# A change to a kernel

A Trainium2 kernel in Tile. Each change is traced through the code before it is run; then its result is given, and at the end why.

## The inputs

From the reference program:

~~~python
D_MODEL = 1024
BATCH = 1
SEQ = 512
DEPTH = 2
N_MIXERS = 2
SB_HEADS = 16
SB_HEAD_DIM = D_MODEL // SB_HEADS
Q_BLOCK = 128
D_RNN = (D_MODEL * 5) // 4
LRU_BLOCKS = 10
LRU_BLOCK_W = D_RNN // LRU_BLOCKS
CONV_W = 4
LRU_C = 8.0
D_FF = ((8 * D_MODEL // 3 + 127) // 128) * 128
N_SUB = 3
MACARON_W = 0.5
EPS = 1e-6
N_SB_LAYERS = (DEPTH + 1) // 2
N_LRU_LAYERS = DEPTH // 2
HEAD_DIM = 64
ROPE_THETA = 10000.0
RMS_EPS = 1e-6
N_BRANCH = 3
A_HEADS = 6
A_WIDTH = A_HEADS * HEAD_DIM
A_BLOCK = 256
A_TOPK = 3
A_QCHUNK = 32
B_HEADS = 6
B_WIDTH = B_HEADS * HEAD_DIM
B_KV_DIM = HEAD_DIM
B_TOPK = 256
B_IDX_HEADS = 4
B_IDX_DIM = HEAD_DIM
B_QCHUNK = 128
C_GROUPS = ((128, 1), (512, 4), (2048, 16))
C_SLOTS = 4
C_HEADS = C_SLOTS * len(C_GROUPS)
C_WIDTH = C_SLOTS * HEAD_DIM
C_BLOCK = 128
IN_WIDTH = sum(IN_SPLITS)
IN_OFFSETS = tuple(int(o) for o in np.cumsum(IN_SPLITS)[:-1])
_drawn_inputs = setup_inputs
def setup_inputs(seed=0):
    out = dict(first_inputs(seed))
    for name, value in second_inputs(seed + 1).items():
        if name != "x":
            out[name + "_2"] = value
    return out
def setup_inputs(seed=0):
    import zlib
    import numpy as np
    out = dict(_drawn_inputs(seed))
    spreads = {}
    factors = {'lru_b_r': 5.628, 'norm_g_2': 5.272, 'final_norm_g_2': 2.808}
    for name, (base, spread) in spreads.items():
        noise = np.random.default_rng([zlib.crc32(name.encode()), seed]).standard_normal(out[name].shape)
        drawn = base * np.exp(spread * noise) if base else spread * noise
        out[name] = jnp.asarray(drawn.astype(out[name].dtype))
    for name, factor in factors.items():
        out[name] = (out[name] * factor).astype(out[name].dtype)
    return out
~~~

## The kernel

This version passes the check below. Parts that the changes do not touch are left out, as marked.

~~~python
import contextlib
import heapq
import numpy as np
import concourse.bass as bass
from concourse import mybir
import concourse._compat as _compat
def _warn_once_fixed(msg, *args, **kwargs):
    pass
_compat.warn_once_per_call_stack = _warn_once_fixed
_compat.log.warn_once_per_call_stack = _warn_once_fixed
try:
    bass.log.warn_once_per_call_stack = _warn_once_fixed
# ... lines 13 to 18 left out
OP = mybir.AluOpType
S = 512
D = 1024
KD = 8
DFF = 2816
KF = 22
# ... lines 25 to 38 left out
    return np.concatenate([s + ROPE for s in starts])
def _each(br, *names):
    return [f"{n}{br}{m}" for m in range(KD) for n in names]
HYBRID_ORDER = (
    "idx vab aqk0 aqk1 ag0 aqk2 ag1 ag2 cv0 cqk00 cqk01 cg0 cg1 cv1 mg00 br00 mg01 br01 cqk10 mg02 br02 mg03 br03 "
# ... lines 44 to 52 stand in the diff
        gu = [("ffn_w_gu", (l, i), span(128 * f + (DFF if u else 0))) for f in range(KF) for u in (0, 1)]
        n = FIRST[l, i]
        jobs = [("first", gu[:n], KD)]
        jobs += [(f"gu{j}", [gu[j]], KD) for j in range(n, 2 * KF)]
        jobs += [(f"dn{m}", [("ffn_w_down", (l, i), span(128 * m))], KF) for m in range(KD)]
        segs.append((f"ffn{l}{i}", jobs, mods))
    def mod(l, s, j, a, b):
        return ((l, s, j), a, b)
    ffn(0, 0, [mod(0, 0, 2, 0.16, 0.28), mod(0, 1, 1, 0.28, 0.40), mod(0, 1, 0, 0.40, 0.52), mod(0, 1, 2, 0.52, 0.64),
               mod(0, 2, 1, 0.68, 0.78), mod(0, 2, 0, 0.78, 0.88), mod(0, 2, 2, 0.88, 0.98)])
# ... lines 63 to 66 left out
    jobs = [("first", [q(0), k(0), q(1), k(1)], KD)]
    for o in STICK_ORDER:
        n = int(o[-1])
        if o[0] == "v":
            jobs.append((o, [("sb_w_qkv", (0,), span(2 * D + 512 * n, 512))], KD))
        else:
            jobs.append((o, [q(n), k(n)], KD))
    for part, pairs in enumerate(STICK_PARTS):
        jobs += [(f"wo{part}{m}", [("sb_w_o", (0,), span(128 * m))], pairs) for m in range(KD)]
    segs.append(("sb", jobs, []))
# ... lines 77 to 97 left out
    for l in range(2):
        def w(cols):
            return ("w_in_2", (l,), cols)
        jobs = []
        ab = np.concatenate([span(O_AV, 384), span(O_BV, 64), span(O_IW, 4), np.full(60, -1)])
        jobs.append(("idx", [w(ropecols(O_BK, O_IK)), w(ropecols(O_IQ, O_IQ + 64)), w(ropecols(O_IQ + 128, O_IQ + 192))], KD))
        jobs.append(("vab", [w(ab)], KD))
# ... lines 105 to 116 left out
        for br, (name, kt) in enumerate((("w_br_a_2", 3), ("w_br_b_2", 3), ("w_br_c_2", 2))):
            for m in range(KD):
                todo[f"mg{br}{m}"] = [w(span(O_MG + D * br + 128 * m))], KD
                todo[f"br{br}{m}"] = [(name, (l,), span(128 * m))], kt
        for m in range(KD):
            todo[f"out{m}"] = [("w_out_2", (l,), span(128 * m))], KD
# ... lines 123 to 129 stand in the diff
    for name, jobs, _ in segs:
        for job in jobs:
# ... lines 132 to 138 stand in the diff
    return range(job[2]) if isinstance(job[2], int) else job[2]
def layout(segs):
    slots, chunk_span = [], []
    for name, jobs, mods in segs:
        a = len(slots)
        for job in jobs:
            for kt in rows_of(job):
                for arr, ix, cols in job[1]:
                    n = len(cols) // 128
                    assert len(slots) % n == 0, (name, job[0])
                    for j in range(n):
                        slots.append((arr, ix, kt, cols[128 * j:128 * j + 128]))
        chunk_span.append((a / 8, len(slots) / 8))
    while len(slots) % 8:
        slots.append(None)
    entries = []
    at = {}
    for (name, jobs, mods), (a, b) in zip(segs, chunk_span):
        for vec, f0, f1 in mods:
# ... lines 158 to 168 stand in the diff
    entries = entries[:n]
    out = np.zeros((len(entries), 128, 1024), np.float32)
    for i, e in enumerate(entries):
        if e[0] in ("mod", "col"):
            (l, s, j), kt = e[1], e[2]
            c0 = (s * 3 + j) * D
            m = arrays["mod_w"][l]
            if e[0] == "mod":
                out[i] = m[128 * kt:128 * kt + 128, c0:c0 + D]
            else:
                m = m[:, c0 + 128 * kt:c0 + 128 * kt + 128]
                out[i] = m.reshape(KD, 128, 128).transpose(1, 0, 2).reshape(128, 1024)
            continue
        for j, t in enumerate(e[1]):
            if t is None:
                continue
            arr, ix, kt, cols = t
# ... lines 186 to 189 left out
            keep = cols >= 0
            n_ = int(keep.sum())
            if n_ and (cols[:n_] == cols[0] + np.arange(n_)).all():
# ... lines 193 to 203 left out
def pack_vecs(a):
    cols = [a["c"].reshape(-1), a["mod_b"].reshape(-1), a["norm_g"].reshape(-1), a["final_norm_g"].reshape(-1),
# ... lines 206 to 208 left out
def constants():
    p = np.arange(128)[:, None]
    j = np.arange(128)[None, :]
    ident = np.eye(128, dtype=np.float32)
# ... lines 213 to 217 left out
    rc = np.cos(ang[:, f]).T.astype(np.float32)
    rs = (np.sin(ang[:, f]).T * sign).astype(np.float32)
# ... lines 220 to 227 left out
    return {
        "k_ident": ident,
# ... lines 230 to 233 left out
CONST_SHAPES = {"k_ident": (128, 128), "k_rope": (128, 1024), "k_mask": (128, 1152), "k_stick": (128, 512)}
class Gen:
    def __init__(self, it):
        self.it = it
        self.done = False
class Kern:
# ... lines 240 to 246 stand in the diff
    def __init__(self, tc, io, upto=None):
        self.tc, self.nc, self.io = tc, tc.nc, io
        self.upto = upto
        self.vt = 0.0
# ... lines 251 to 255 left out
    def spawn(self, it, delay=0.0):
        g = Gen(it)
        if delay <= 0:
            self.step(g)
        else:
            self.seq += 1
            heapq.heappush(self.heap, (self.vt + delay, self.seq, g))
        return g
# ... lines 264 to 271 left out
    def pump(self):
        while self.heap and self.heap[0][0] <= self.vt:
            _, _, g = heapq.heappop(self.heap)
            self.step(g)
    def drain(self, cond=lambda: False):
        while self.heap and not cond():
            self.vt = max(self.vt, self.heap[0][0])
            _, _, g = heapq.heappop(self.heap)
            self.step(g)
    def need(self, cond):
        self.pump()
        if not cond():
            self.drain(cond)
        assert cond()
    def name(self, base):
        self.uid += 1
        return f"{base}_{self.uid}"
    def t(self, base="t", cols=512, dt=F32):
        return self.arena.tile([128, cols], dt, name=self.name(base), tag="t", bufs=self.NSLOT)
    def wide(self):
        return self.arena.tile([128, 1664], F32R, name=self.name("wide"), tag="wide", bufs=4)
    def tiny(self, base="s", cols=16, dt=F32):
        return self.small.tile([128, cols], dt, name=self.name(base), tag="s", bufs=40)
    def bank(self, tag):
        self.need(lambda: self.live[tag] < self.BANKS[tag])
        self.live[tag] += 1
        return self.psum.tile([128, 512], F32, name=self.name(tag), tag=tag, bufs=self.BANKS[tag])
    def get(self, tag):
        me = object()
        line = self.lines[tag]
        line.append(me)
        while line[0] is not me or self.live[tag] >= self.BANKS[tag]:
            yield 0.2
        line.pop(0)
        return self.bank(tag)
    def rel(self, tag, n=1):
        self.live[tag] -= n
    def mm(self, out, lhsT, rhs, start, stop, cost=None):
        if cost is None:
            n = 1
            for x in rhs.shape[1:]:
                n *= x
            cost = max(0.119, n * 0.00042)
            if lhsT.dtype == F32:
                cost = max(0.23, n * 0.00168)
        self.nc.tensor.matmul(out, lhsT, rhs, start=start, stop=stop, skip_group_check=True)
        self.vt += cost
    def transpose(self, out, in_):
        self.nc.tensor.transpose(out, in_, self.ident[:in_.shape[0], :in_.shape[0]])
        self.vt += 0.119
    def split(self, src, base="h", engine=None):
        h = self.t(base + "H", dt=F32R)
        self.nc.scalar.copy(h, src)
        l = self.t(base + "L", dt=F32R)
        (engine or self.nc.vector).tensor_tensor(l, src, h.bitcast(F32), OP.subtract)
        return h, l
    def stream_init(self, entries):
        self.entries = entries
        self.e_dma = 0
        self.e_conv = 0
        self.raws = {}
        self.parts = {}
# ... lines 334 to 340 stand in the diff
        self.pool_low = 0.0
        self.pool_credit = 0.0
    def stream_dma(self):
# ... lines 344 to 353 stand in the diff
                self.in_ring += 1
            else:
                break
            self.raws[self.e_dma] = raw
            self.e_dma += 1
    def stream_step(self):
# ... lines 360 to 375 stand in the diff
                    nc.vector.scalar_tensor_tensor(a, w, c, a, OP.mult, OP.add)
            if kt == KD - 1:
                self.full.add(vec)
# ... lines 379 to 399 stand in the diff
                self.pool_credit += self.pool_low
                eng = nc.vector
                if self.pool_credit >= 1.0:
                    self.pool_credit -= 1.0
                    eng = nc.gpsimd
# ... lines 405 to 427 stand in the diff
                nc.vector.tensor_scalar(a, w, c, None, OP.mult)
# ... lines 429 to 434 stand in the diff
    def take(self, n):
        c, o = divmod(self.slot, 4)
        self.ahead(c)
        self.parts.pop(c - 1, None)
        self.slot += n
        h, l = self.parts[c]
        return h[:, 128 * o:128 * (o + n)], l[:, 128 * o:128 * (o + n)]
    def job(self, name):
        j = self.jobs.pop(0)
        assert j[0] == name, (j[0], name)
        return j
    def proj(self, name, mov, tags=("mm",) * 4):
        job = self.job(name)
        n = len(job[1])
        rows = list(rows_of(job))
        ps = [self.bank(tags[j]) for j in range(n)]
        for i, kt in enumerate(rows):
            xh, xl = mov(kt)
            for j in range(n):
                wh, wl = self.take(1)
                self.mm(ps[j], wh, xh, i == 0, False)
                self.mm(ps[j], wh, xl, False, False)
                self.mm(ps[j], wl, xh, False, i == len(rows) - 1)
                self.pump()
        return ps
    def proj_tok(self, name, stat, banks):
        job = self.job(name)
        n = len(job[1][0][2])
        for kt in range(KD):
            wh, wl = self.take(n // 128)
            for b in range(4):
                out, first = banks[b]
# ... lines 467 to 471 left out
    def mod_end(self, vec, ps, m=0):
        l, s, j = vec
        nc = self.nc
        if vec not in self.mods:
            self.mods[vec] = self.modp.tile([128, 8], F32, name=self.name("mod"), tag="mod", bufs=10)
        n = ps.shape[1]
        out = self.mods[vec][:, m:m + n]
        nc.vector.tensor_tensor(out, ps, self.vec("mod_b", 8 * (9 * l + 3 * s + j) + m, n), OP.add)
        if j == 1:
            nc.vector.scalar_tensor_tensor(out, out, 1.0, self.vec("norm_g", 8 * (3 * l + s) + m, n), OP.add, OP.mult)
        elif j == 2:
            nc.vector.tensor_scalar(out, out, 1.0, 1.0 if s == 1 else 0.5, OP.add, OP.mult)
    def mod_vec(self, vec):
        ps = self.bank("T")
        a = self.acc.pop(vec)
        for m in range(KD):
            self.mm(ps[:, m:m + 1], a[m // 4][:, 128 * (m % 4):128 * (m % 4) + 128], self.ones[:, 0:1], m == 0, True)
        self.mod_end(vec, ps[:, 0:8])
        self.rel("T")
    def vec(self, name, a=0, n=None):
        o, w = VECS[name]
        return self.vecs[:, o + a:o + a + (w - a if n is None else n)]
    def square(self, m):
        nc = self.nc
        for key in range(2 if self.twice else 1):
            q = self.t("sq" if m == 0 else "sqt")
            if key:
                nc.scalar.activation(q, self.x[m], AF.Square, scale=self.vec("final_norm_g", m, 1))
            elif m == KD - 1 or self.quick:
                nc.scalar.activation(q, self.x[m], AF.Square)
            else:
                nc.gpsimd.tensor_tensor(q, self.x[m], self.x[m], OP.mult)
# ... lines 504 to 510 stand in the diff
    def rsqrt(self, v):
        nc = self.nc
        i = self.tiny("ri", 4, I32)
        nc.vector.tensor_scalar(i, v.bitcast(I32), 1, None, OP.logical_shift_right)
        y = self.tiny("ry", 4)
        nc.vector.tensor_scalar(y.bitcast(I32), i, -1.0, float(0x5F3759DF), OP.mult, OP.add)
        t = self.tiny("rt", 4)
        for _ in range(3):
            nc.vector.tensor_tensor(t, y, y, OP.mult)
            nc.vector.scalar_tensor_tensor(t, t, -0.5, v, OP.mult, OP.mult)
            nc.vector.scalar_tensor_tensor(y, t, 1.5, y, OP.add, OP.mult)
        return y
    def spread(self, y, tag):
        d = self.t("diag")
        for b in range(4):
            self.nc.vector.tensor_scalar(d[:, 128 * b:128 * b + 128], self.ident, y[:, b:b + 1], None, OP.mult)
        ps = self.bank(tag)
        return d, ps
    def spread_mm(self, d, ps):
        for b in range(4):
            self.mm(ps[:, 128 * b:128 * b + 128], self.ones, d[:, 128 * b:128 * b + 128], b == 0, True)
    def mean_eps(self, st):
        v = self.tiny("v", 4)
        self.nc.vector.tensor_scalar(v, st, 1.0 / D, 1e-6, OP.mult, OP.add)
        return v
    def stats(self, tag="z"):
        nc = self.nc
        st = self.bank(tag)
        n = 2 if self.twice else 1
        for key in range(n):
# ... lines 541 to 546 left out
        if self.twice:
# ... lines 548 to 550 left out
            nc.vector.tensor_scalar(v, v, 1e-6, None, OP.add)
            y = self.rsqrt(v)
            nc.vector.tensor_tensor(y, y, ys[0], OP.mult)
            ys.append(y)
        return st, ys
    def last_norm(self):
        nc = self.nc
        st, (y,) = self.stats()
        self.rel("z")
        d, bc = self.spread(y, "o")
        self.spread_mm(d, bc)
        g = self.vec("final_norm_g_2")
        for m in range(KD):
            o = self.t("out")
            nc.vector.scalar_tensor_tensor(o, self.x[m], g[:, m:m + 1], bc, OP.mult, OP.mult)
            nc.sync.dma_start(self.io["out"][m], o)
        self.rel("o")
    def h_high(self, kt, gs, shift, bc):
        nc = self.nc
        t = self.t("ht")
        nc.vector.scalar_tensor_tensor(t, self.x[kt], gs[:, kt:kt + 1], bc, OP.mult, OP.mult)
        h = self.t("hH", dt=F32R)
        l = self.t("hL", dt=F32R)
        s = shift[:, kt:kt + 1]
# ... lines 575 to 667 stand in the diff
        g = self.gain[:, m:m + 1]
        h = self.t("gH", dt=F32R)
        l = self.t("gL", dt=F32R)
        nc.scalar.activation(h, self.x[m], AF.Identity, scale=g)
        nc.vector.scalar_tensor_tensor(l, self.x[m], g, h.bitcast(F32), OP.mult, OP.subtract)
        self.hnext.append((h, l))
        if self.save:
            d = self.dram.tile([128, 512], F32, name=self.name("xd"), tag="xd", bufs=2 * KD)
            nc.sync.dma_start(d, self.x[m])
            self.xd.append(d)
    def begin(self, l, s, tags):
        nc = self.nc
        scale, shift = self.mods[l, s, 1], self.mods[l, s, 0]
        hu, self.hnext, self.gain = self.hnext, [], None
        self.h = []
        job = self.job("first")
# ... lines 684 to 690 stand in the diff
            self.rel("o")
            d, bc = self.spread(self.rsqrt(v), "o")
            yield self.CHAIN[1]
            self.spread_mm(d, bc)
            self.inv = self.t("inv")
            nc.scalar.copy(self.inv, bc)
            yield self.CHAIN[2]
            low = None
            for kt in range(KD):
                nxt = self.h_high(kt, scale, shift, bc)
                if low:
                    low()
                low = nxt
                if kt == KD - 1:
                    low()
                    self.rel("o")
                yield 1.3
        with self.tc.manual_schedule():
            g = self.spawn(factors())
            ps = [self.bank(tags[j]) for j in range(n)]
            for kt in range(KD):
                xh, xl = hu[kt]
                for j in range(n):
                    wh, wl = self.take(1)
                    self.mm(ps[j], wh, xh, kt == 0, False)
                    self.mm(ps[j], wh, xl, False, False)
# ... lines 717 to 732 stand in the diff
        nc = self.nc
        s = 2 * i
# ... lines 735 to 757 stand in the diff
            yield 0.8
            lo = low[f] if f < 12 else self.t("aL", dt=F32R)
# ... lines 760 to 783 stand in the diff
            self.need(lambda: kt in act)
            return act[kt]
        gate = self.mod_of((l, s, 2))
        if i == 0:
            self.gain = self.mod_of((l, 1, 1))
        else:
            self.gain = self.mod_of((1, 0, 1)) if l == 0 else self.fgain
        for m in range(KD):
            ps, = self.proj(f"dn{m}", mov)
            nc.vector.scalar_tensor_tensor(self.x[m], ps, gate[:, m:m + 1], self.x[m], OP.mult, OP.add)
            self.rel("mm")
            self.whole(m)
            self.mods_done()
    def mod_of(self, vec):
        if vec not in self.mods:
            self.mod_vec(vec)
        return self.mods[vec]
    def mods_done(self):
        for vec in list(self.full):
            self.mod_of(vec)
        self.full.clear()
# ... lines 805 to 825 left out
    def join(self, out, ps, e, view=lambda ap: (ap, ap)):
# ... lines 827 to 864 left out
        ps = yield from self.get("o")
        pt = self.pt.pop(head)
        for kt in range(4):
# ... lines 868 to 870 left out
    def stick(self):
# ... lines 872 to 909 left out
        def qk_evac(p, qp, kp, late=(None, None), tag="mm"):
# ... lines 911 to 920 left out
        def unit(pk):
# ... lines 922 to 945 left out
            T = yield from self.get("T")
# ... lines 947 to 974 left out
        ps, late = self.begin(0, 1, ("z", "z", "mm", "mm"))
        self.spawn(qk_evac(0, *ps[:2], late[:2], "z"))
        self.spawn(qk_evac(1, *ps[2:], late[2:]))
        self.spawn(driver())
        self.pool_low = 0.5
        for name in STICK_ORDER:
            n = int(name[-1])
            if name[0] == "v":
                banks = [self.bank("mm") for _ in range(4)]
                self.proj_tok(name, stat, [(b, True) for b in banks])
                self.spawn(v_evac(n, banks))
            else:
                qp, kp = self.proj(name, self.hmov)
                self.spawn(qk_evac(n, qp, kp))
        self.h = None
        gate = self.mod_of((0, 1, 2))
        split = {}
        def mov(kt):
            self.need(lambda: kt in O)
            if kt not in split:
                split[kt] = self.split(O[kt], "o")
            return split[kt]
# ... lines 997 to 1002 stand in the diff
                self.rel("mm")
# ... lines 1004 to 1010 stand in the diff
        lam = self.vec("lam")
        t = [self.const.tile([128, KR], F32, name=f"lru{i}") for i in range(6)]
        nc.scalar.activation(t[0], lam, AF.Abs)
        nc.scalar.activation(t[0], t[0], AF.Exp, scale=-1.0)
        nc.scalar.activation(t[0], t[0], AF.Ln, bias=1.0)
        nc.vector.tensor_scalar(t[1], lam, -1.0, 0.0, OP.mult, OP.max)
        nc.vector.tensor_tensor(t[1], t[1], t[0], OP.add)
        nc.vector.tensor_scalar(t[2], t[1], 0.5 * 8.0, None, OP.mult)
        nc.vector.tensor_scalar(t[3], t[2], -1.0, None, OP.mult)
        nc.vector.tensor_scalar(t[4], self.vec("b_r"), 0.5, None, OP.mult)
        nc.vector.tensor_scalar(t[5], self.vec("b_i"), 0.5, None, OP.mult)
        self.sp4, self.nsp4, self.hbr, self.hbi = t[2:]
    def lru(self):
# ... lines 1024 to 1026 left out
        def conv(n, ps, late=None, tag="mm"):
            x = xc[n] = self.t("xc")
            if late is not None:
                t = self.t("xt")
                nc.vector.tensor_tensor(t, ps, self.inv, OP.mult)
                self.rel(tag)
                yield 0.6
                nc.scalar.activation(t, t, AF.Identity, bias=late)
# ... lines 1035 to 1094 left out
        ps, late = self.begin(1, 1, tags)
        for n in range(4):
            self.spawn(conv(n, ps[n], late[n], tags[n]))
        late = []
        for name in [j[0] for j in self.jobs]:
# ... lines 1100 to 1118 left out
            else:
# ... lines 1120 to 1123 left out
                def mov(kt):
                    self.need(lambda: kt in y)
                    return y[kt]
# ... lines 1127 to 1138 left out
    def rope(self, ps, view=None):
# ... lines 1140 to 1158 left out
    def softmax(self, pk, key, mask, store=None, normal=True):
        nc = self.nc
        z = (yield from self.get("z"))
        T = self.t("T")
# ... lines 1163 to 1166 left out
        for i, (head, b, ks) in enumerate(pk):
# ... lines 1168 to 1170 left out
            at = (mx[:, i:i + 1], sm[:, i:i + 1]) if store is None else store(head, b)
# ... lines 1172 to 1183 left out
        for i, (c, w, at) in enumerate(segs):
# ... lines 1185 to 1192 left out
        ps = (yield from self.get("T"))
# ... lines 1194 to 1196 left out
    def hybrid(self, l):
# ... lines 1198 to 1202 left out
        inv = {}
        self.pool_low = 0.5
# ... lines 1205 to 1208 left out
        waiting, queue = list(PAIRS), []
# ... lines 1210 to 1220 left out
        def factors():
            st, ys = self.stats(tag="o")
            self.rel("o")
            y = ys[-1]
            d, bc = self.spread(y, "o")
            self.spread_mm(d, bc)
            inv["row"] = self.t("inv")
            nc.scalar.copy(inv["row"], bc)
            nc.vector.tensor_tensor(self.rc, self.rc, bc, OP.mult)
            nc.vector.tensor_tensor(self.rs, self.rs, bc, OP.mult)
            self.rel("o")
            if self.twice:
                d, bc = self.spread(ys[0], "o")
                self.spread_mm(d, bc)
                inv["x"] = self.t("inv")
                nc.scalar.copy(inv["x"], bc)
                self.rel("o")
            self.twice = False
            yd = self.dram.tile([4, 128], F32, name=self.name("yd"), tag="yd", bufs=2)
            y2 = self.iwp.tile([128, 12], F32, name=self.name("y2"), tag="y2", bufs=2)
            nc.vector.tensor_copy(y2[:, 0:4], y)
            nc.vector.tensor_scalar(y2[:, 8:12], y, 1.0 / 16.0, None, OP.mult)
            nc.sync.dma_start(yd.rearrange("b p -> p b"), y2[:, 0:4])
            nc.sync.dma_start(y2[:, 4:8], yd.rearrange("a (i r) -> (a i) r", r=4))
            inv["token"], inv["dilated"], inv["sixteenth"] = y2[:, 0:4], y2[:, 4:8], y2[:, 8:12]
# ... lines 1246 to 1276 left out
        def pair_evac(kind, j, qp, kp, view=None):
# ... lines 1278 to 1280 left out
            while waiting[0] != f"{kind}{j}":
# ... lines 1282 to 1288 left out
            waiting.pop(0)
# ... lines 1290 to 1303 left out
        def choose():
            for b in (1, 2, 3):
                w = 128 * (b + 1)
                acc = self.t("pick")
# ... lines 1308 to 1507 left out
        ps = self.proj("idx", self.hmov)
# ... lines 1509 to 1557 left out
        for name in HYBRID_ORDER[2:]:
            kind, p = name.rstrip("0123456789"), [int(c) for c in name if c.isdigit()]
            if kind in ("aqk", "bq", "cqk"):
                key, j = ("AB"[kind == "bq"], p[0]) if kind != "cqk" else (f"C{p[0]}", p[1])
# ... lines 1562 to 1565 left out
            elif name == "cv0":
                banks = [self.bank("mm") for _ in range(2)]
                cols = [banks[b // 2][:, 256 * (b % 2):256 * (b % 2) + 256] for b in range(4)]
# ... lines 1569 to 1591 left out
        def mov(kt):
            self.need(lambda: type(merged[kt]) is tuple)
            return merged[kt]
# ... lines 1595 to 1610 left out
    def run(self):
        tc, nc = self.tc, self.nc
        with contextlib.ExitStack() as es:
            ent = es.enter_context
            self.const = ent(tc.tile_pool(name="const", bufs=1))
            self.modp = ent(tc.tile_pool(name="modp", bufs=1))
            self.small = ent(tc.tile_pool(name="small", bufs=1))
            self.iwp = ent(tc.tile_pool(name="iwp", bufs=1))
            self.wpool = ent(tc.tile_pool(name="wpool", bufs=1))
            self.arena = ent(tc.tile_pool(name="arena", bufs=1))
            self.psum = ent(tc.tile_pool(name="psum", bufs=1, space=bass.MemoryType.PSUM))
            self.dram = ent(tc.tile_pool(name="dram", bufs=1, space=bass.MemoryType.DRAM))
            self.body()
    def body(self):
# ... lines 1625 to 1627 left out
        self.segs = {n: list(j) for n, j, _ in segs}
        self.late = first_slots(segs)
        self.mods = {}
        self.twice = False
        self.quick = False
        self.sq = {}
        self.gain, self.save, self.hnext, self.xd = None, False, [], []
        self.vecs = self.const.tile([128, NVEC], F32, name="vecs")
# ... lines 1636 to 1642 stand in the diff
                    nc.sync.dma_start(self.io["out"][m], self.x[m])
                return True
        for l in range(2):
            for i in range(2):
                self.jobs = self.segs[f"ffn{l}{i}"]
                if (l, i) == (1, 1):
                    self.twice = self.save = True
                    self.fgain = self.modp.tile([128, 8], F32, name="gain")
                    nc.vector.tensor_tensor(self.fgain, self.vec("final_norm_g"), self.vec("norm_g_2", 0, 8), OP.mult)
# ... lines 1652 to 1656 left out
                if l == 0:
                    self.jobs = self.segs["sb"]
                    self.stick()
                else:
                    self.lru_consts()
                    self.jobs = self.segs["lru"]
                    self.lru()
                if shown("sb" if l == 0 else "lru"):
# ... lines 1665 to 1672 left out
def kernel(**inputs):
# ... lines 1674 to 1684 left out
    io = {n: nc.dram_tensor(n, v.shape, mybir.dt.from_np(v.dtype), kind="ExternalInput").ap() for n, v in arrays.items()}
    io["out"] = nc.dram_tensor("out", (KD, 128, S), F32, kind="ExternalOutput").ap()
# ... lines 1687 to 1691 left out
~~~

## The check

Each version is built for the chip and then run in the instruction-level simulator with its race detector on. The run must end, and the outputs must be finite and agree with the reference within bounds. A version can fail by a data race, a semaphore race, a deadlock, NaN or inf, wrong values, a read of memory that it has not written, or a refusal by the build. The simulator fills memory that was never written with NaN and refuses most reads of bytes that still belong to an earlier tile. Tile gives a tile its slot at its first write; tiles of one tag take their slots in the order in which the code first writes them, while other ready work may be reordered; a deadlock over slots is found when the kernel is built.

## Change 1, to the kernel above

~~~diff
--- before.py
+++ after.py
@@ -44,9 +44,10 @@
     "cqk11 mg04 br04 bq0 mg05 br05 cqk20 mg06 br06 bq1 cqk21 mg07 br07 bq2 bg0 bg1 bg2").split()
 HYBRID_ORDER += _each(2, "mg") + _each(2, "br") + _each(1, "mg") + _each(1, "br") + [f"out{m}" for m in range(KD)]
 PAIRS = "A0 A1 A2 C00 C01 C10 C11 B0 C20 C21 B1 B2".split()
-FIRST = {(0, 0): 6, (0, 1): 3, (1, 0): 3, (1, 1): 3}
+FIRST = {(0, 0): 6, (0, 1): 4, (1, 0): 4, (1, 1): 4}
 STICK_ORDER = "v0 qk2 qk3 qk4 qk5 v1 qk6 qk7".split()
 STICK_PARTS = range(0, 6), range(6, 8)
+START = "c0 w0 c1 w1 c2 c3 w2 c4 w3 c5 c6 w4 c7 w5 m0 m1 w6 m2 m3 m4 w7 m5 m6 m7"
 def segments():
     segs = []
     def ffn(l, i, mods):
@@ -123,7 +124,7 @@
         jobs = jobs[:2] + [(n,) + todo[n] for n in HYBRID_ORDER[2:]]
         segs.append((f"hy{l}", jobs, []))
     return segs
-LATE = {"sb": (0, 1), "ffn01": (0, 2), "ffn10": (1, 0), "lru": (1, 1), "ffn11": (1, 2)}
+LATE = {"ffn00": (0, 0), "sb": (0, 1), "ffn01": (0, 2), "ffn10": (1, 0), "lru": (1, 1), "ffn11": (1, 2)}
 def first_slots(segs):
     out = {}
     slot = 0
@@ -132,7 +133,9 @@
             for kt in rows_of(job):
                 for j, (_, _, cols) in enumerate(job[1]):
                     if name in LATE and job[0] == "first":
-                        out[slot] = (LATE[name], kt, j, len(job[1]))
+                        out[slot] = (LATE[name], kt, j)
+                    elif name == "ffn00" and job[0] in ("gu6", "gu7"):
+                        out[slot] = ((0, 0), kt, int(job[0][2:]))
                     slot += len(cols) // 128
     return out
 def rows_of(job):
@@ -158,11 +161,16 @@
             for kt in range(KD):
                 c = int(a + (b - a) * (f0 + (f1 - f0) * (kt + 0.5) / KD))
                 at.setdefault(c, []).append(("mod", vec, kt))
+    for e in START.split():
+        kt = int(e[1:])
+        if e[0] == "w":
+            entries.append(("w", slots[8 * kt:8 * kt + 8]))
+        else:
+            entries.append(("col", (0, 0, 1), kt) if e[0] == "c" else ("mod", (0, 0, 0), kt))
+    n = sum(e[0] == "w" for e in START.split())
     for c in range(len(slots) // 8):
-        for kt in range(KD):
-            if c == FIRST[0, 0] * kt // 8:
-                entries += [("col", (0, 0, j), kt) for j in (1, 0)]
-        entries.append(("w", slots[8 * c:8 * c + 8]))
+        if c >= n:
+            entries.append(("w", slots[8 * c:8 * c + 8]))
         entries += at.get(c, [])
     return entries
 def pack(entries, arrays, n=None):
@@ -240,7 +248,8 @@
     NSLOT = 76
     RAW = 4
     PAIRS_IN = 3
-    CHAIN = 2.6, 4.0, 1.0
+    KEEP = 8
+    CHAIN = 3.4,3.0,1.0
     PACE = {"S": 3.5, "A": 7.0, "B": 8.0, "C0": 7.0, "C1": 7.0, "C2": 7.0}
     AHEAD = 4
     BANKS = {"mm": 4, "z": 2, "T": 1, "o": 1}
@@ -334,7 +343,7 @@
         self.slot = 0
         self.w_conv = 0
         self.acc = {}
-        self.cols, self.ncols = {}, 0
+        self.cols, self.ncols, self.n_w, self.kept = {}, 0, 0, []
         self.in_ring = 0
         self.full = set()
         self.wshift = {}
@@ -344,10 +353,16 @@
         nc = self.nc
         while self.e_dma < len(self.entries):
             src = self.io["ws"][self.e_dma]
-            if self.entries[self.e_dma][0] == "col":
+            e = self.entries[self.e_dma]
+            if e[0] == "col" or e[0] == "w" and self.n_w < self.KEEP:
                 raw = [self.t("col"), self.t("col")]
+                self.n_w += e[0] == "w"
                 for j in range(2):
                     nc.sync.dma_start(raw[j], src[:, 512 * j:512 * j + 512])
+                if e[0] == "col":
+                    x = self.t("x")
+                    nc.sync.dma_start(x, self.io["xT"][e[2]])
+                    self.x.append(x)
             elif self.in_ring < self.RAW:
                 raw = self.wpool.tile([128, 1024], F32, name=self.name("raw"), tag="raw", bufs=self.RAW)
                 nc.sync.dma_start(raw, src)
@@ -360,16 +375,18 @@
         self.stream_dma()
         e = self.entries[self.e_conv]
         raw = self.raws.pop(self.e_conv)
-        if e[0] != "col":
+        if type(raw) is not list:
             self.in_ring -= 1
+            raw = [raw[:, 0:512], raw[:, 512:1024]]
+        elif e[0] == "w":
+            self.kept.append((4 * self.w_conv, raw))
         nc = self.nc
         if e[0] == "mod":
             vec, kt = e[1], e[2]
             if kt == 0:
                 self.acc[vec] = [self.t("acc"), self.t("acc")]
             c = self.cact[:, kt:kt + 1]
-            for j, a in enumerate(self.acc[vec]):
-                w = raw[:, 512 * j:512 * j + 512]
+            for w, a in zip(raw, self.acc[vec]):
                 if kt == 0:
                     nc.vector.tensor_scalar(a, w, c, None, OP.mult)
                 else:
@@ -379,21 +396,17 @@
         elif e[0] == "col":
             vec, m = e[1], e[2]
             c = self.cact
-            for j in range(2):
-                if vec[2] == 0:
-                    for kt in range(4):
-                        w = raw[j][:, 128 * kt:128 * kt + 128]
-                        nc.scalar.activation(w, w, AF.Identity, scale=c[:, 4 * j + kt:4 * j + kt + 1])
-                else:
-                    r = raw[j].rearrange("p (k c) -> p k c", k=4)
-                    cj = c[:, 4 * j:4 * j + 4]
-                    cj = bass.AP(tensor=cj.tensor, offset=cj.offset, ap=[list(cj.ap[0]), list(cj.ap[1]), [0, 128]])
-                    nc.vector.tensor_tensor(r, r, cj, OP.mult)
-            self.cols[vec[2], m] = raw
+            for kt in range(4):
+                w = raw[1][:, 128 * kt:128 * kt + 128]
+                nc.scalar.activation(w, w, AF.Identity, scale=c[:, 4 + kt:5 + kt])
+            r = raw[0].rearrange("p (k c) -> p k c", k=4)
+            c = bass.AP(tensor=c.tensor, offset=c.offset, ap=[list(c.ap[0]), [list(c.ap[1])[0], 4], [0, 128]])
+            nc.vector.tensor_tensor(r, r, c, OP.mult)
+            self.cols[m] = raw
             self.ncols += 1
         else:
             for j in range(2):
-                w = raw[:, 512 * j:512 * j + 512]
+                w = raw[j]
                 h = self.wpool.tile([128, 512], F32R, name=self.name("wh"), tag="wh", bufs=self.AHEAD + 1)
                 l = self.wpool.tile([128, 512], F32R, name=self.name("wl"), tag="wl", bufs=self.AHEAD + 1)
                 self.nc.scalar.copy(h, w)
@@ -405,23 +418,24 @@
                 eng.tensor_tensor(l, w, h.bitcast(F32), OP.subtract)
                 self.parts[self.w_conv] = (h, l)
                 self.w_conv += 1
-            self.shifts(raw, 4 * self.w_conv - 8)
+                if 4 * self.w_conv > 8 * self.KEEP:
+                    self.shifts(w, 4 * self.w_conv - 4)
         self.e_conv += 1
         self.stream_dma()
     def shifts(self, raw, slot):
         nc = self.nc
         o = 0
-        while o < 8:
+        while o < 4:
             if slot + o not in self.late:
                 o += 1
                 continue
-            at, kt, j, n = self.late[slot + o]
+            at, kt, j = self.late[slot + o]
             e = o + 1
-            while e < 8 and self.late.get(slot + e, (0, None))[:2] == (at, kt):
+            while e < 4 and self.late.get(slot + e) == (at, kt, j + e - o) and (j + e - o) % 4:
                 e += 1
-            if at not in self.wshift:
-                self.wshift[at] = self.t("wshift", 128 * n)
-            a = self.wshift[at][:, 128 * j:128 * (j + e - o)]
+            if (at, j // 4) not in self.wshift:
+                self.wshift[at, j // 4] = self.t("wshift")
+            a = self.wshift[at, j // 4][:, 128 * (j % 4):128 * (j % 4 + e - o)]
             c = self.mods[at + (0,)][:, kt:kt + 1]
             w = raw[:, 128 * o:128 * e]
             if kt == 0:
@@ -429,6 +443,17 @@
             else:
                 nc.vector.scalar_tensor_tensor(a, w, c, a, OP.mult, OP.add)
             o = e
+    def shift_cols(self, at, n):
+        cols = self.bank("T")
+        for j in range(n):
+            w = self.wshift[at, j // 4][:, 128 * (j % 4):128 * (j % 4) + 128]
+            self.mm(cols[:, j:j + 1], w, self.ones[:, 0:1], j == 0, True)
+        for j in range(0, n, 4):
+            self.wshift.pop((at, j // 4))
+        late = self.tiny("late", n)
+        self.nc.scalar.copy(late, cols[:, 0:n])
+        self.rel("T")
+        return [late[:, j:j + 1] for j in range(n)]
     def ahead(self, c):
         while self.w_conv < c + 1 + self.AHEAD and self.e_conv < len(self.entries):
             self.stream_step()
@@ -504,7 +529,7 @@
             if m == 0:
                 self.sq[key] = q
             else:
-                (nc.vector if m == KD - 1 else nc.gpsimd).tensor_tensor(self.sq[key], self.sq[key], q, OP.add)
+                (nc.vector if m == KD - 1 or self.quick and m in (5,6) else nc.gpsimd).tensor_tensor(self.sq[key], self.sq[key], q, OP.add)
     def colsum(self, ps, col, tile, first):
         for b in range(4):
             self.mm(ps[:, col + b:col + b + 1], tile[:, 128 * b:128 * b + 128], self.ones[:, 0:1], first and b == 0, True)
@@ -575,93 +600,99 @@
         nc.scalar.activation(h, t, AF.Identity, bias=s)
         self.h.append((h, l))
         return lambda: nc.vector.scalar_tensor_tensor(l, t, s, h.bitcast(F32), OP.add, OP.subtract)
-    def h_tiles(self, gs, shift, bc):
-        self.h = []
-        low = None
-        for kt in range(KD):
-            nxt = self.h_high(kt, gs, shift, bc)
-            if low:
-                low()
-            low = nxt
-        low()
-    def load_first(self):
+    def start(self, tags):
         nc = self.nc
         nc.sync.dma_start(self.vecs, self.io["vecs"])
+        nc.sync.dma_start(self.ident, self.io["k_ident"])
         self.x = []
-        for m in range(KD):
-            x = self.t("x")
-            nc.sync.dma_start(x, self.io["xT"][m])
-            self.x.append(x)
-        nc.sync.dma_start(self.ident, self.io["k_ident"])
         self.stream_dma()
         nc.gpsimd.memset(self.ones, 1.0)
         nc.scalar.activation(self.cact, self.vec("c"), AF.Silu)
-    def first_norm(self):
-        nc = self.nc
-        st = self.bank("z")
         self.pool_low = 1.0
-        for j in range(2):
-            self.mods[0, 0, j] = self.modp.tile([128, 8], F32, name=self.name("mod"), tag="mod", bufs=10)
+        gs = self.mods[0, 0, 1] = self.modp.tile([128, 8], F32, name=self.name("mod"), tag="mod", bufs=10)
+        ps = self.bank("T")
+        hu, acc, late = [], [], []
         def products(m):
-            while self.ncols < 2 * min(m + 1, KD):
+            while self.ncols < min(m + 1, KD):
                 self.stream_step()
         def adds(m):
             if m < KD:
-                for j in (1, 0):
-                    a, b = self.cols[j, m]
-                    nc.gpsimd.tensor_tensor(a, a, b, OP.add)
+                a, b = self.cols[m]
+                nc.gpsimd.tensor_tensor(a, a, b, OP.add)
         def reduces(m):
             if m < KD:
-                for j in (1, 0):
-                    a, _ = self.cols[j, m]
-                    s = self.cols[j, m] = self.t("acc", 128)
-                    nc.vector.tensor_reduce(s, a.rearrange("p (k c) -> p c k", k=4), mybir.AxisListType.X, OP.add)
-        acc = None
-        for m in range(KD):
+                a, _ = self.cols[m]
+                s = self.cols[m] = self.t("acc", 128)
+                nc.vector.tensor_reduce(s, a.rearrange("p (k c) -> p c k", k=4), mybir.AxisListType.X, OP.add)
+        def tile(m):
+            self.mm(ps[:, m:m + 1], self.cols.pop(m), self.ones[:, 0:1], m == 0, True)
+            self.mod_end((0, 0, 1), ps[:, m:m + 1], m)
+            h = self.t("gH", dt=F32R)
+            l = self.t("gL", dt=F32R)
+            g = gs[:, m:m + 1]
+            nc.scalar.activation(h, self.x[m], AF.Identity, scale=g)
+            nc.vector.scalar_tensor_tensor(l, self.x[m], g, h.bitcast(F32), OP.mult, OP.subtract)
+            hu.append((h, l))
             q = self.t("sq")
             nc.scalar.activation(q, self.x[m], AF.Square)
-            if acc is None:
-                acc = q
+            if acc:
+                nc.vector.tensor_tensor(acc[0], acc[0], q, OP.add)
             else:
-                nc.vector.tensor_tensor(acc, acc, q, OP.add)
-        self.colsum(st, 0, acc, True)
+                acc.append(q)
+        def mov(kt):
+            if len(hu) < min(kt + 2, KD):
+                tile(kt + 1)
+                adds(kt + 2)
+                products(kt + 3)
+                reduces(kt + 2)
+            elif kt == KD - 1 and acc:
+                self.rel("T")
+                g = self.spawn(factors())
+            return hu[kt]
+        def factors():
+            st = self.bank("o")
+            self.colsum(st, 0, acc.pop(), True)
+            v = self.mean_eps(st[:, 0:4])
+            self.rel("o")
+            d, bc = self.spread(self.rsqrt(v), "o")
+            yield 2.0
+            self.spread_mm(d, bc)
+            self.inv = self.t("inv")
+            nc.scalar.copy(self.inv, bc)
+            self.rel("o")
+            vec = (0, 0, 0)
+            while vec not in self.full:
+                yield 0.2
+            self.full.discard(vec)
+            shift = self.mod_of(vec)
+            low = None
+            for kt in range(KD):
+                nxt = self.h_high(kt, gs, shift, self.inv)
+                if low:
+                    low()
+                low = nxt
+                if kt == KD - 1:
+                    low()
+                yield 1.3
+            for slot, raw in self.kept:
+                for j in range(2):
+                    self.shifts(raw[j], slot + 4 * j)
+                    yield 0.7
+            self.kept = []
+            late.extend(self.shift_cols((0, 0), 8))
         products(0)
         adds(0)
-        d, bc = self.spread(self.rsqrt(self.mean_eps(st[:, 0:4])), "o")
-        self.spread_mm(d, bc)
-        self.rel("z")
-        self.h = []
-        ps = self.bank("T")
-        gs, shift = self.mods[0, 0, 1], self.mods[0, 0, 0]
-        def tile(m):
-            for j in (1, 0):
-                at = 8 * (1 - j) + m
-                self.mm(ps[:, at:at + 1], self.cols.pop((j, m)), self.ones[:, 0:1], at == 0, True)
-            for j in (1, 0):
-                at = 8 * (1 - j) + m
-                self.mod_end((0, 0, j), ps[:, at:at + 1], m)
-            return self.h_high(m, gs, shift, bc)
         reduces(0)
         products(1)
         adds(1)
-        low = tile(0)
+        tile(0)
         products(2)
-        low()
         reduces(1)
-        def mov(kt):
-            if len(self.h) < min(kt + 2, KD):
-                low = tile(kt + 1)
-                adds(kt + 2)
-                products(kt + 3)
-                low()
-                reduces(kt + 2)
-            return self.h[kt]
-        def end():
-            self.pool_low = 0.0
-            self.rel("T")
-            self.rel("o")
-            self.hmov, self.h_end = self.hmov_all, lambda: None
-        self.hmov, self.h_end = mov, end
+        self.h = []
+        return self.proj("first", mov, tags), hu, late
+    def h_of(self, kt):
+        self.need(lambda: len(self.h) > min(kt + 1, KD - 1))
+        return self.h[kt]
     def whole(self, m):
         nc = self.nc
         self.square(m)
@@ -684,7 +715,7 @@
         n = len(job[1])
         self.pool_low = 1.0
         def factors():
-            yield self.CHAIN[0]
+            yield self.CHAIN[0] if (l, s) != (0, 2) else 7.0
             st = self.bank("o")
             self.colsum(st, 0, self.sq.pop(0), True)
             v = self.mean_eps(st[:, 0:4])
@@ -717,16 +748,10 @@
                     self.mm(ps[j], wl, xh, False, kt == KD - 1)
                     self.pump()
                 if kt == 5:
-                    cols = self.bank("T")
-                    w = self.wshift.pop((l, s))
-                    for j in range(n):
-                        self.mm(cols[:, j:j + 1], w[:, 128 * j:128 * j + 128], self.ones[:, 0:1], j == 0, True)
-                    late = self.tiny("late", n)
-                    nc.scalar.copy(late, cols[:, 0:n])
-                    self.rel("T")
+                    late = self.shift_cols((l, s), n)
             self.need(lambda: g.done)
         self.pool_low = 0.0
-        return ps, [late[:, j:j + 1] for j in range(n)]
+        return ps, late
     def hmov_all(self, kt):
         return self.h[kt]
     def ffn(self, l, i):
@@ -735,23 +760,29 @@
         act = {}
         wide = [self.wide() for _ in range(4)]
         low = [wide[f // 3][:, 512 * (f % 3):512 * (f % 3) + 512] for f in range(12)]
-        def evac(f, g, u, lg, lu, tags=("mm", "mm")):
+        def evac(f, g, u, lg=None, lu=None, tags=("mm", "mm")):
             sg = self.t("sg")
+            a = self.t("a")
             if lg is None:
                 nc.scalar.activation(sg, g, AF.Silu)
-            else:
-                nc.vector.tensor_tensor(sg, g, self.inv, OP.mult)
-                yield 0.5
-                nc.scalar.activation(sg, sg, AF.Silu, bias=lg)
-            yield 0.7
-            a = self.t("a")
-            if lu is None:
+                yield 0.7
                 nc.vector.tensor_tensor(a, sg, u, OP.mult)
             else:
+                if tags[0]:
+                    nc.vector.tensor_tensor(sg, g, self.inv, OP.mult)
+                else:
+                    sg = g
                 nc.vector.tensor_tensor(a, u, self.inv, OP.mult)
-                nc.vector.scalar_tensor_tensor(a, a, lu, sg, OP.add, OP.mult)
             for tag in tags:
-                self.rel(tag)
+                if tag:
+                    self.rel(tag)
+            if lg is not None:
+                yield 0.5
+                while lg() is None:
+                    yield 0.3
+                nc.scalar.activation(sg, sg, AF.Silu, bias=lg())
+                yield 0.7
+                nc.vector.scalar_tensor_tensor(a, a, lu(), sg, OP.add, OP.mult)
             yield 0.8
             h = self.t("aH", dt=F32R)
             nc.scalar.copy(h, a)
@@ -760,24 +791,30 @@
             nc.vector.tensor_tensor(lo, a, h.bitcast(F32), OP.subtract)
             act[f] = (h, lo)
         n = FIRST[l, i]
-        tags = ("mm", "mm", "mm", "mm", "z", "z")[:n]
+        tags = ("z", "z", "mm", "mm", "mm", "mm")[:n]
         if (l, i) == (0, 0):
             with self.tc.manual_schedule():
-                self.load_first()
-                self.first_norm()
-                ps = self.proj("first", self.hmov, tags)
-                self.h_end()
-            late = [None] * n
+                ps, hu, cols = self.start(tags)
+                late = [lambda j=j: cols[j] if cols else None for j in range(n + 2)]
+                for f in range(3):
+                    self.spawn(evac(f, ps[2 * f], ps[2 * f + 1], late[2 * f], late[2 * f + 1], tags[2 * f:2 * f + 2]))
+                g, = self.proj("gu6", lambda kt: hu[kt], ("o",))
+                sg = self.t("sg")
+                nc.vector.tensor_tensor(sg, g, self.inv, OP.mult)
+                self.rel("o")
+                u, = self.proj("gu7", lambda kt: hu[kt])
+                self.spawn(evac(3, sg, u, late[6], late[7], (None, "mm")))
+                del hu[:]
+            n = 8
         else:
             ps, late = self.begin(l, s, tags)
-        for f in range(n // 2):
-            self.spawn(evac(f, ps[2 * f], ps[2 * f + 1], late[2 * f], late[2 * f + 1], tags[2 * f:2 * f + 2]))
-        g, lg = (ps[-1], late[-1]) if n % 2 else (None, None)
+            for f in range(n // 2):
+                self.spawn(evac(f, ps[2 * f], ps[2 * f + 1], *[lambda c=c: c for c in late[2 * f:2 * f + 2]], tags[2 * f:2 * f + 2]))
         for j in range(n, 2 * KF):
-            ps, = self.proj(f"gu{j}", self.hmov)
+            ps, = self.proj(f"gu{j}", self.h_of)
             if j % 2:
-                self.spawn(evac(j // 2, g, ps, lg, None))
-            g, lg = ps, None
+                self.spawn(evac(j // 2, g, ps))
+            g = ps
             self.mods_done()
         self.h = None
         def mov(kt):
@@ -997,6 +1034,8 @@
         self.quick = True
         self.gain = self.mod_of((0, 2, 1))
         for part in range(len(STICK_PARTS)):
+            if part:
+                self.pool_low = 0.0
             for m in range(KD):
                 ps, = self.proj(f"wo{part}{m}", mov)
                 nc.vector.scalar_tensor_tensor(self.x[m], ps, gate[:, m:m + 1], self.x[m], OP.mult, OP.add)
@@ -1004,7 +1043,6 @@
                 if part == len(STICK_PARTS) - 1:
                     self.whole(m)
         self.quick = False
-        self.pool_low = 0.0
         self.drain()
     def lru_consts(self):
         nc = self.nc
@@ -1636,7 +1674,7 @@
         self.ident = self.const.tile([128, 128], F32, name="ident")
         self.ones = self.const.tile([128, 128], F32, name="ones")
         self.cact = self.const.tile([128, 8], F32, name="cact")
-        self.hmov, self.h_end = self.hmov_all, lambda: None
+        self.hmov = self.hmov_all
         def shown(name):
             if self.upto == name:
                 for m in range(KD):
~~~

### Trace

1. The hunks, in order.
- `FIRST` becomes 6, 4, 4, 4, and `START` is added.
- `LATE` gains `ffn00`. `self.late` drops its width and tags `gu6` and `gu7` as columns 6 and 7.
- `layout` starts with `START`; `KEEP = 8`; `CHAIN` is retimed.
- `stream_dma` puts the first 8 weight chunks and x in tag `t`.
- `stream_step` handles list raws and keeps eight of them. The `col` work changes, and shifts run per half chunk.
- `shifts` uses groups of four columns, and `shift_cols` is new (bank T).
- `square` moves two adds to Vector.
- `start` replaces `load_first` and `first_norm`, with banks T, o, z, mm.
- `begin` uses `shift_cols`. `evac` takes callables and frees its banks early. `gu6` goes into bank o. `h_of` is new, the `pool_low` resets move, and `h_end` goes.

2. Stream content. "first" has 6 columns x 8 kt = 48 slots = chunks 0..5. `gu6` is slots 48..55 = chunk 6, and `gu7` is 56..63 = chunk 7. `START` names w0..w7, so `n` = 8 and the later loop adds w from c = 8. The segment has 44*8 + 8*22 = 528 slots = 66 chunks, so the earliest mod goes to int(66*0.1675) = 11. No entry is lost or doubled.

3. Shift indices. Half 0 holds j 0..3 at kt 0 and stops at four. Half 1 holds (kt0, j4), (kt0, j5), (kt1, j0), (kt1, j1), and the tuple comparison splits it after j5. `gu6` slots are (kt, 6), one at a time. Every column is first written by its kt == 0 piece: j 0..5 from chunk 0, j6 from slot 48, j7 from slot 56. For unkept chunks, after chunk 8's first half `w_conv` is 17, 68 > 64, slot 64. Kept chunks store `4 * self.w_conv` before the increments, so the bases are 0, 8, and so on. Nothing in `shift_cols((0, 0), 8)` is read unwritten.

4. Do the wh/wl rings (5 slots each) lock, since `ahead` converts two halves at a time? Before kt 0, `products(2)` has converted w0 and w1, so `w_conv` = 4.
- `ahead(0)` converts w2. Half 5 needs half 0 released, whose matmuls need only `hu[0]`, already issued.
- kt 1: `ahead(2)` converts w3. Half 7 waits for half 2, slots 8..11, all kt 1.
- kt 2: `ahead(4)` runs c6 and w4. Half 9 waits for half 4, slots 16..19, of which 18 and 19 belong to kt 3. These need `hu[3]`, made by `tile(3)` in `mov(2)`. Ahead of them on the PE sits `tile(4)`'s matmul, whose column came from `reduces(4)`, also in `mov(2)`. Both precede the blocked copy.

5. Later trips of that ring. kt 4 converts w5 (half 11 waits for half 6, slots 24..27). kt 5 takes w6 (half 13 for half 8, slots 32..35). kt 6 takes w7 (half 15 for half 10, slots 40..43, the last two in kt 7). Before those two the PE runs `colsum`, which needs the sum finished in `tile(7)`, already issued in `mov(6)`. `spread_mm` lies 2.0 past the colsum, while slots 42 and 43 take 6 matmuls, about 1.3. It falls after them, so the cycle does not close.

6. In `gu6`, `ahead(12)` runs m5, m6, m7, then w8. Half 17 waits for slots 48..51. Between them `mod_vec` enters the PE, reading accumulators written by m0..m7, before w8. T was freed at kt 7 after its last `mod_end`. No wait points forward.

7. Can `evac(0)` read `self.inv` before it exists? `factors` is spawned at kt 7. After `yield 2.0` it is resumed by `pump` inside the 18 matmuls (3.87), so `inv` is copied before `start` returns. Bank o is released there too, so `gu6` gets it. Could `mods_done` clear (0,0,0) from `full` and strand `while vec not in self.full`? m7 streams at the first take of `gu6`, the loop polls each 0.2, and `mods_done` first runs after `gu8`. Some 10 units of matmul separate them.

8. `evac` with late columns: `late[j]()` is None until `late.extend`, and the loop yields 0.3 each time. `factors` needs about 10.4 for h and 11.2 for 16 half shifts, then finishes; no bank is held meanwhile, because both products are taken before `self.rel`. `evac(3)` has tags (None, "mm") and uses the `sg` formed while o was live. Its own first `sg` tile is never written, so it takes no slot.

9. Tag `t`, 76 slots. Initial DMA: 16 col + 8 x + 14 for w0..w6 = 38; the loop stops at m4 with 4 in the ring. Near the end of `gu7`: x 8, kept 16, `hu` 16, h up to 16, inv 1, sg/a 7, temporaries about 4, so about 70. After that `hu` goes, then kept shrinks. The total stays under 76, though with little room.

10. `h_of`: need len(h) > min(kt+1, 7). For kt 0 two entries exist, and `low()` of kt 0 was issued in the same step as entry 1. For kt 7, `low()` is called before the yield. Both halves are written before they are read.

11. Operands. Vector multiplies `raw[0]` by `cact` columns 0..3 through a step-0 pattern; ScalarE scales `raw[1]` by columns 4..7. This is SBUF throughout. `self.cact` is used whole with `.tensor` and `.ap`, where before a slice was; other whole tiles are passed as operands, but the attributes on a whole tile are not shown. GpSimd touches only SBUF, in line with the Trainium skill's PSUM page, which gives it no PSUM access.

12. PSUM flags. In T, `m == 0` starts and later columns have no start. The PSUM page states that a start clears bits over the bank, so the other columns overwrite. Each column is written once, so earlier columns keep their data.

13. Values: W·(x·gs)·inv + W·shift, then Silu(g)·u, equals the former normed product. With four columns in `begin`, `shift_cols` runs at kt 5: the take at slot 23 has c = 5 and `w_conv` at least 10, covering 40 slots against 32 needed. The `z` banks for ffn are used by no printed `factors`. `pool_low` now stays 1.0 through ffn00, which only moves subtracts to GpSimd. Whether left-out code still names `h_end` or `h_tiles` cannot be seen.

14. Weighing: no fault is followed to an end. The riskiest new access is the deferred read of the kept raws with `mods[0,0,0]`. It is closed by `while vec not in self.full` before `mod_of(vec)` and by the raws' own `t` tiles. Remaining doubt lies in slot pressure and in scheduling once the manual section ends. The forecast is a pass.

Verdict before the run: it passes the check (chance of passing: 80 in 100).

### Result

The version passed the check.

## Why change 1 passed

A near version read memory that it had not written, or went out of bounds:

~~~text
RuntimeError: Attempt to read data for sbuf tensor hL_191_778 (id: 186) accessed memory that's potentially conflicting with
  - sq_56_207 (line 299, 
~~~

From that version to this one:

~~~diff
--- before.py
+++ after.py
@@ -672,6 +672,7 @@
                     low()
                 low = nxt
+                if kt == KD - 1:
+                    low()
                 yield 1.3
-            low()
             for slot, raw in self.kept:
                 for j in range(2):
@@ -691,5 +692,5 @@
         return self.proj("first", mov, tags), hu, late
     def h_of(self, kt):
-        self.need(lambda: len(self.h) > kt)
+        self.need(lambda: len(self.h) > min(kt + 1, KD - 1))
         return self.h[kt]
     def whole(self, m):
~~~

The fragile place is the handover from `factors` to `gu8` onwards. `h_high` appends `(h, l)` to `self.h` with only `h` written. The low half is written later by the returned lambda, which runs after the next tile's `h_high`. So the presence of an entry does not mean that `l` exists.

The passing text has `self.need(lambda: len(self.h) > min(kt + 1, KD - 1))`. For kt 0 to 6, entry kt+1 must be present, and `low()` for kt is issued in that same step, with no yield between. For kt 7, eight entries suffice, because `if kt == KD - 1: low()` stands before `yield 1.3`.

The near version asked only `len(self.h) > kt` and issued the last `low()` after the final yield. `proj` could then issue `self.mm(ps[j], wh, xl, False, False)` on an `hL` tile whose writer came later in program order. Its message names a read of `hL_191_778` meeting `sq_56_207`. That fits a tile without a slot of its own at the read, where an earlier `sq` tile had been. Which kt it was is not printed.

The deciding rule comes from the code and the checker's statement: Tile gives a slot at the first write, so that write must be issued before any read. In the near version the last `low()`, standing after the final yield, allowed the read.

On a chip. No chip run of this version is shown, and a pass in the simulator leaves that open.

The trace in hindsight. The forecast was right. Step 10 decided it: it tested `h_of` at kt 0 and kt 7 and named the `low()` before the yield. Step 14 still ranked another access, the kept raws, as riskiest.

Step 7 is false in "Some 10 units of matmul separate them": `gu6`, `gu7` and `gu8` are 72 matmuls at 0.215, about 15.5, so its conclusion stands.

Step 9's 70 is an estimate that leaves out the two `wshift` tiles; "The total stays under 76" was not proved there. The pass settles that no slot deadlock arose, and settles the doubts over `cact.tensor` and over left-out users of `h_end` or `h_tiles`.

To carry over. When a list entry is published before one of its tiles is written, check that each consumer's condition implies the deferred write has been issued, and test the last index separately from the middle ones.
